# A change to a kernel

A Trainium2 kernel in Tile. Each change is traced through the code before it is run; then its result is given, and at the end why.

## The inputs

From the reference program:

~~~python
D_MODEL = 1024
BATCH = 1
SEQ = 256
DEPTH = 2
CTX_LEN = 256
GRID_W = 64
CONV_DIM = 512
CONV_K = 31
NA_HEADS = 8
HEAD_DIM = 64
NA_DIM = NA_HEADS * HEAD_DIM
NA_KH_MAX = 8
NA_KW = 16
ROPE_THETA = 10000.0
FFN_DIM = 2816
FFN_CONV_K = 3
N_BRANCH = 2
EPS = 1e-6
GLU_END = 2 * CONV_DIM
QKV_END = GLU_END + 3 * NA_DIM
IN_DIM = QKV_END + N_BRANCH * D_MODEL
N_MIXERS = 2
SB_HEADS = 16
SB_HEAD_DIM = D_MODEL // SB_HEADS
Q_BLOCK = 128
D_RNN = (D_MODEL * 5) // 4
LRU_BLOCKS = 10
LRU_BLOCK_W = D_RNN // LRU_BLOCKS
CONV_W = 4
LRU_C = 8.0
D_FF = ((8 * D_MODEL // 3 + 127) // 128) * 128
N_SUB = 3
MACARON_W = 0.5
N_SB_LAYERS = (DEPTH + 1) // 2
N_LRU_LAYERS = DEPTH // 2
_drawn_inputs = setup_inputs
def setup_inputs(seed=0):
    out = dict(first_inputs(seed))
    for name, value in second_inputs(seed + 1).items():
        if name != "x":
            out[name + "_2"] = value
    return out
def setup_inputs(seed=0):
    import zlib
    import numpy as np
    out = dict(_drawn_inputs(seed))
    spreads = {}
    factors = {'norm1_g': 8.0,
     'conv_dw_b': 6.096,
     'conv_ln_g': 8.0,
     'conv_ln_b': 8.0,
     'na_rpb': 8.0,
     'norm2_g': 5.443,
     'ffn_dw_b': 4.849,
     'lru_b_r_2': 7.524,
     'lru_b_i_2': 3.331,
     'final_norm_g_2': 2.803}
    for name, (base, spread) in spreads.items():
        noise = np.random.default_rng([zlib.crc32(name.encode()), seed]).standard_normal(out[name].shape)
        drawn = base * np.exp(spread * noise) if base else spread * noise
        out[name] = jnp.asarray(drawn.astype(out[name].dtype))
    for name, factor in factors.items():
        out[name] = (out[name] * factor).astype(out[name].dtype)
    return out
~~~

## The kernel

This version passes the check below. Parts that the changes do not touch are left out, as marked.

~~~python
import math
from contextlib import ExitStack
import numpy as np
import concourse.bass as bass
import concourse.tile as tile
from concourse import mybir
from concourse._compat import with_exitstack
F32 = mybir.dt.float32
F32R = mybir.dt.float32r
AF = mybir.ActivationFunctionType
ALU = mybir.AluOpType
AX = mybir.AxisListType
P = 128
D = 1024
T = 256
KD = 8
FFN = 2816
KF = 22
CK = 31
CPAD = 15
UW = T + 2 * CPAD
RNN = 1280
KR = 10
EPS = 1e-6
NEG = -1.0e30
N_HALVES = 562
FILL_NS = 15000
LZ = 4
LE = 4
# ... lines 30 to 35 left out
C_ID, C_ONE, C_R, C_U, C_TRI, C_COS, C_SIN = 0, 128, 256, 384, 512, 640, 896
NC_COLS = 1152
_VEC = [
    ("c", 8), ("c_ctx", 8), ("c_2", 8),
    ("b_ada", 96), ("mod_b", 144),
    ("norm1_g", 16), ("norm2_g", 16), ("final_norm_g", 8),
    ("norm_g_2", 48), ("final_norm_g_2", 8),
    ("conv_dw", 248), ("conv_dw_b", 8), ("conv_ln_g", 8), ("conv_ln_b", 8),
# ... lines 44 to 46 left out
VO = {}
# ... lines 48 to 51 left out
NV_COLS = _o
class Weights:
    AHEAD_LOAD = 2
    AHEAD_SPLIT = 2
    on_dve = 0
    def __init__(self, nc, pool_raw, pool_hl, dram):
        self.nc, self.pr, self.ph, self.dram = nc, pool_raw, pool_hl, dram
        self.pos = 0
        self.order = []
        self.raw = {}
        self.hl = {}
        self.n_load = 0
        self.n_head = 0
        self.n_split = 0
        self.heads = {}
    def load_to(self, i):
        while self.n_load <= min(i, N_HALVES - 1):
            t = self.pr.tile([P, 1024], F32, tag="raw", name="raw")
            self.nc.sync.dma_start(out=t, in_=self.dram[self.n_load])
            self.raw[self.n_load] = t
            self.n_load += 1
    def head_to(self, i):
        while self.n_head <= min(i, N_HALVES - 1):
            self.load_to(self.n_head)
            h = self.ph.tile([P, 1024], F32R, tag="whi", name="whi", bufs=4)
            if self.on_dve and self.n_head % self.on_dve == 0:
                self.nc.vector.tensor_copy(h, self.raw[self.n_head])
            else:
                self.nc.scalar.copy(h, self.raw[self.n_head])
            self.heads[self.n_head] = h
            self.n_head += 1
    def split_to(self, i):
        while self.n_split <= min(i, N_HALVES - 1):
            self.head_to(self.n_split + 1)
            r = self.raw.pop(self.n_split)
            h = self.heads.pop(self.n_split)
            l = self.ph.tile([P, 1024], F32R, tag="wlo", name="wlo")
            self.nc.vector.tensor_tensor(l, r, h.bitcast(F32), op=ALU.subtract)
            self.hl[self.n_split] = (h, l)
            self.n_split += 1
            self.load_to(self.n_split + self.AHEAD_LOAD - 1)
    def block(self, key, r0, c0, n=1):
        half, o = divmod(self.pos, 8)
        assert o + n <= 8
        self.split_to(half + self.AHEAD_SPLIT)
        if o == 0:
            self.hl.pop(half - 1, None)
        h, l = self.hl[half]
        self.order.append((key, r0, c0, n))
        self.pos += n
        s = slice(o * P, (o + n) * P)
        return h[:, s], l[:, s]
@with_exitstack
def two_block_kernel(ctx: ExitStack, tc: tile.TileContext, order, xT_d, ctxT_d, wst, mv, vec_d, cst_d, rpb_d, wri_d, out_d):
    nc = tc.nc
    V, S, PE, G = nc.vector, nc.scalar, nc.tensor, nc.gpsimd
    one = ctx.enter_context(tc.tile_pool(name="one", bufs=1))
    praw = ctx.enter_context(tc.tile_pool(name="praw", bufs=3))
    phl = ctx.enter_context(tc.tile_pool(name="phl", bufs=3))
    pada = ctx.enter_context(tc.tile_pool(name="pada", bufs=4))
    ptmp = ctx.enter_context(tc.tile_pool(name="ptmp", bufs=8))
    psml = ctx.enter_context(tc.tile_pool(name="psml", bufs=6))
    pslot = ctx.enter_context(tc.tile_pool(name="pslot", bufs=1))
    pps = ctx.enter_context(tc.tile_pool(name="pps", bufs=5, space=bass.MemoryType.PSUM))
    cst = one.tile([P, NC_COLS], F32, name="cst")
    vec = one.tile([P, NV_COLS], F32, name="vec")
    xT = one.tile([P, KD, 2 * T], F32, name="xT")
    csil = one.tile([P, 24], F32, name="csil")
    crep = one.tile([P, 2, KD, 2, 16], F32, name="crep")
    mod = one.tile([P, 30 + 12, KD], F32, name="mod")
    eps_c = one.tile([P, 1], F32, name="eps_c")
    am = one.tile([P, 16, KD], F32, name="am")
    ident, ones = cst[:, C_ID:C_ID + P], cst[:, C_ONE:C_ONE + P]
    rmat, umat = cst[:, C_R:C_R + P], cst[:, C_U:C_U + P]
    cos_t, sin_t = cst[:, C_COS:C_COS + T], cst[:, C_SIN:C_SIN + T]
    def vcol(name, i, n=1):
        return vec[:, VO[name] + i:VO[name] + i + n]
    class Slots:
        def __init__(self, first, w, dt=F32):
            self.first, self.w, self.dt, self.t = first, w, dt, {}
        def __getitem__(self, i):
            per = 512 // self.w
            s = i // per
            if self.first + s >= 24:
                if not self.t:
                    self.t[0] = wide()
                return self.t[0][:, i * self.w:i * self.w + self.w]
            if s not in self.t:
                n = f"s{self.first + s}"
                self.t[s] = pslot.tile([P, 512], self.dt, tag=n, name=n)
            o = i % per * self.w
            return self.t[s][:, o:o + self.w]
    def wide():
        return pslot.tile([P, 2288], F32, tag="wide", name="wide")
    def tmp(w=512, dt=F32):
        return ptmp.tile([P, 512], dt, tag="tmp", name="tmp")[:, :w]
    def psum():
        return pps.tile([P, 512], F32, tag="ps", name="ps")
    def po():
        return pps.tile([P, 512], F32, tag="po", name="po", bufs=1)
    h_hi = h_lo = pbig = None
    ssq = one.tile([P, 2 * T], F32, name="ssq")
    rstd = one.tile([P, 2 * T], F32, name="rstd")
    def open_block(stack, n_tok):
        nonlocal h_hi, h_lo, pbig
        b = n_tok // T
        p = stack.enter_context(tc.tile_pool(name=f"blk{b}", bufs=1))
        h_hi = p.tile([P, KD, 2 * T + 2], F32R, name=f"h_hi{b}")
        h_lo = p.tile([P, KD, 2 * T], F32R, name=f"h_lo{b}")
        pbig = stack.enter_context(tc.tile_pool(name=f"pbig{b}", bufs=2))
    W = Weights(nc, praw, phl, wst)
    order.append(W)
    mvq = []
    bg = []
    def pump(ns):
        while ns > 0 and bg:
            try:
                cost = next(bg[0])
            except StopIteration:
                bg.pop(0)
                continue
            if not cost:
                break
            ns -= cost
    def finish(g):
        for _ in g:
            pass
        for lst in (bg, mvq):
            if g in lst:
                lst.remove(g)
    ada_loaded = {}
    ada_next = [2 * KD]
    def ada_first():
        for g in range(2):
            for k in range(KD):
                for h in range(2):
                    n = (g * KD + k) * 2 + h
                    if n < 24:
                        t = pslot.tile([P, 512], F32, tag=f"s{n}", name=f"s{n}")
                    elif n < 28:
                        if n == 24:
                            wd = wide()
                        t = wd[:, 512 * (n - 24):512 * (n - 23)]
                    else:
                        t = tmp()
                    nc.sync.dma_start(out=t, in_=mv[g, k, :, 512 * h:512 * h + 512])
                    ada_loaded[g * KD + k, h] = t
    def ada_load(n):
        while ada_next[0] < min(n, 30 * KD):
            g, k = divmod(ada_next[0], KD)
            t = pada.tile([P, 1024], F32, tag="ada", name="ada")
            nc.sync.dma_start(out=t, in_=mv[g, k])
            for h in range(2):
                ada_loaded[ada_next[0], h] = t[:, 512 * h:512 * h + 512]
            ada_next[0] += 1
    def matvec(g, cset, jobs):
        q = pps.tile([P, 512], F32, tag="mv", name="mv", bufs=2)
        for k in range(0, KD, 2):
            n = g * KD + k
            if g > 1:
                ada_load(n + 4)
            for e in range(2):
                for h in range(2):
                    r = 64 * h + 32 * e
                    PE.matmul(
                        q[r:r + 32, :], lhsT=crep[:, cset, k + e].rearrange("p a b -> p (a b)"),
                        rhs=ada_loaded.pop((n + e, h)), start=k == 0, stop=k == KD - 2,
                    )
            if g > 1:
                ada_load(n + 6)
            yield 900
        while fin:
            finalize()
        rows = pada.tile([P, 512], F32, tag="rows", name="rows", bufs=1)
        S.copy(rows, q)
        fin.append((g, rows, jobs))
    def finalize():
        g, rows, jobs = fin.pop(0)
        q = psum()
        for j in range(4):
            PE.transpose(q[:, j * P:j * P + P], rows[:, j * P:j * P + P], ident)
        qv = q.rearrange("p (j h e x) -> p h e j x", j=4, h=2, e=2)
        for v, slot, bcol in jobs:
            m = mod[:, slot, :].rearrange("p (h j) -> p h j", h=2)
            b = vec[:, bcol:bcol + KD].rearrange("p (h j) -> p h j", h=2)
            V.tensor_tensor(m, qv[:, :, 0, :, 16 * v], b, op=ALU.add)
            V.tensor_tensor(m, qv[:, :, 1, :, 16 * v], m, op=ALU.add)
    fin = []
    mv_tasks = {}
    for l in range(2):
        for j in range(6):
            jobs = [(0, l * 6 + j, VO["b_ada"] + 48 * l + 8 * j)]
            if l == 0 or j < 2:
                jobs.append((1, 30 + (j if l == 0 else 6 + j), VO["b_ada"] + 48 * l + 8 * j))
            mv_tasks[l * 6 + j] = matvec(l * 6 + j, 0, jobs)
    for l in range(2):
        for j in range(9):
            s = 12 + 9 * l + j
            mv_tasks[s] = matvec(s, 1, [(0, s, VO["mod_b"] + 72 * l + 8 * j)])
    def fill(steps):
        while steps > 0 and mvq:
            try:
                if next(mvq[0]):
                    steps -= 1
            except StopIteration:
                mvq.pop(0)
    hooks = []
    deferred = []
    now = [0]
    since = [0]
    def after(n, fn):
        deferred.append((now[0] + n, fn))
    def run_deferred():
        for d in [d for d in deferred if d[0] <= now[0]]:
            deferred.remove(d)
            d[1]()
    def finish_deferred():
        while deferred:
            now[0] += 1
            run_deferred()
    def tick(pe_ns):
        now[0] += 1
        run_deferred()
        if fin:
            finalize()
        if hooks:
            try:
                next(hooks[0])
            except StopIteration:
                hooks.pop(0)
        since[0] += pe_ns
        if since[0] > FILL_NS:
            since[0] -= FILL_NS
            fill(1)
    def drain_hooks():
        while hooks:
            tick(0)
    def need(*slots):
        for s in slots:
            finish(mv_tasks[s])
            while any(f[0] <= s for f in fin):
                finalize()
    ss_last = [None]
    def ss_add(k, t0, t1):
        x = xT[:, k, t0:t1]
        if k == 0:
            S.activation(ssq[:, t0:t1], x, AF.Square)
        elif k == KD - 1:
            ss_last[0] = tmp(t1 - t0)
            S.activation(ss_last[0], x, AF.Square)
        else:
            q = tmp(t1 - t0)
            S.activation(q, x, AF.Square)
            V.tensor_tensor(ssq[:, t0:t1], ssq[:, t0:t1], q, op=ALU.add)
    def rsqrt(y, q, n, width):
        S.activation(y, q, AF.Abs_reciprocal_sqrt, scale=1.0 / width, bias=eps_c)
        v, t = tmp(n), tmp(n)
        V.tensor_scalar(v, q, -0.5 / width, -0.5 * EPS, op0=ALU.mult, op1=ALU.add)
        V.tensor_tensor(t, y, y, op=ALU.mult)
        V.tensor_tensor(t, t, v, op=ALU.mult)
        V.scalar_tensor_tensor(y, t, 1.5, y, op0=ALU.add, op1=ALU.mult)
    def rstd_of(t0, t1, steps=3):
        n = t1 - t0
        fill(1)
        q = psum()
        PE.matmul(q[:, :n], lhsT=ones, rhs=ssq[:, t0:t1], start=True, stop=False)
        PE.matmul(q[:, :n], lhsT=ones, rhs=ss_last[0], start=False, stop=True)
        fill(steps - 1)
        rsqrt(rstd[:, t0:t1], q[:, :n], n, D)
    lazy = []
    def norm_split(segs):
        assert not lazy
        g = norm_tiles(segs)
        lazy.extend([lambda: next(g, None)] * (KD + 1))
    def norm_tiles(segs):
        rests = []
        def rest(k, t0, t1, hp, s):
            V.scalar_tensor_tensor(
                h_lo[:, k, t0:t1], hp, s, h_hi[:, k, t0:t1].bitcast(F32), op0=ALU.add, op1=ALU.subtract
            )
        for k in range(KD):
            for t0, t1, a, sh in segs:
                hp = tmp(t1 - t0)
                V.scalar_tensor_tensor(
                    hp, xT[:, k, t0:t1], a[:, k:k + 1], rstd[:, t0:t1], op0=ALU.mult, op1=ALU.mult
                )
                s = sh[:, k:k + 1]
                S.activation(h_hi[:, k, t0:t1], hp, AF.Identity, bias=s)
                if len(rests) == len(segs):
                    rest(*rests.pop(0))
                rests.append((k, t0, t1, hp, s))
            if k < KD - 1:
                yield
        yield
        for r in rests:
            rest(*r)
    early = []
    n_early = [0]
    def norm_early(sc, sh, g):
        slot = 4 + 2 * (n_early[0] % 2)
        n_early[0] += 1
        a = scaled(slot, sc, g)
        hi, lo = h_hi[:, :, 2 * T], h_hi[:, :, 2 * T + 1]
        S.copy(hi, sh)
        V.tensor_tensor(lo, sh, hi.bitcast(F32), op=ALU.subtract)
        early.append((a, sh))
    def early_tile(k):
        a = early[0][0][:, k:k + 1]
        hi = h_hi[:, k, T:2 * T]
        S.activation(hi, xT[:, k, :T], AF.Copy, scale=a)
        V.scalar_tensor_tensor(h_lo[:, k, T:2 * T], xT[:, k, :T], a, hi.bitcast(F32), op0=ALU.mult, op1=ALU.subtract)
    def proj_early(key, cols, n, evac, pump_ns, n_early=8):
        def mm(q, k, c):
            wh, wl = W.block(key, k * P, c)
            PE.matmul(q[:, :T + 2], lhsT=wh, rhs=h_hi[:, k, T:], start=k == 0, stop=False)
            PE.matmul(q[:, :T], lhsT=wh, rhs=h_lo[:, k, T:], start=False, stop=False)
            PE.matmul(q[:, :T + 2], lhsT=wl, rhs=h_hi[:, k, T:], start=False, stop=k == KD - 1)
        def late(q, r):
            b = psml.tile([P, 1], F32, tag="eb", name="eb")
            V.tensor_reduce(b, q[:, T:T + 2], axis=AX.X, op=ALU.add)
            V.tensor_tensor(r, q[:, :T], rstd[:, :T], op=ALU.mult)
            return b
        part = cols[:4]
        qs = [psum() for _ in part]
        for k in range(KD):
            if k == 2:
                rstd_of(0, T, 0)
                norm_split([(0, T) + early.pop()])
            if k >= LZ and lazy:
                lazy.pop(0)()
            for q, c in zip(qs, part):
                mm(q, k, c)
        er = pbig.tile([P, 4, T], F32, tag="pt", name="pt")
# ... lines 385 to 387 left out
        def evacs():
            for t in todo:
                evac(*t)
                yield
        hooks.append(evacs())
        for j, c in enumerate(cols[4:n_early]):
            q = psum()
            for k in range(KD):
                mm(q, k, c)
                if k % LE == 2 and lazy:
                    lazy.pop(0)()
            tick(2600)
            r = tmp(T)
            evac(c, r, late(q, r))
        while lazy:
            lazy.pop(0)()
        proj(key, cols[n_early:], range(KD), hrhs(0, T), T, evac, pump_ns)
    def scaled(slot, sc, g):
        a = am[:, slot]
        V.scalar_tensor_tensor(a, sc, 1.0, g, op0=ALU.add, op1=ALU.mult)
        return a
    def mm3(q, wb, rh, rl, start, stop):
        wh, wl = wb
        PE.matmul(q, lhsT=wh, rhs=rh, start=start, stop=False)
        PE.matmul(q, lhsT=wh, rhs=rl, start=False, stop=False)
        PE.matmul(q, lhsT=wl, rhs=rh, start=False, stop=stop)
    def proj(key, cols, ks, rhs, n, evac, pump_ns, r0=0, group=1):
        i = 0
        while i < len(cols):
            part = cols[i:i + group]
            i += len(part)
            ns = len(part) * len(ks) * 3 * n * 0.425
            qs = [psum() for _ in part]
            for j, k in enumerate(ks):
                for _ in range(2 if j == 0 else 1):
                    if lazy:
                        lazy.pop(0)()
                for q, c in zip(qs, part):
                    rh, rl = rhs(k)
                    mm3(q[:, :n], W.block(key, r0 + k * P, c), rh, rl, j == 0, j == len(ks) - 1)
                if group > 1 and not lazy:
                    pump(pump_ns * group / len(ks))
            if group == 1:
                pump(pump_ns)
            for c, q in zip(part, qs):
                evac(c, q)
            tick(ns)
            group = 1
    def hrhs(t0, t1):
        return lambda k: (h_hi[:, k, t0:t1], h_lo[:, k, t0:t1])
    def split_out(hi, lo, src):
        S.copy(hi, src)
        after(1, lambda: V.tensor_tensor(lo, src, hi.bitcast(F32), op=ALU.subtract))
    def seg_view(ap, ns):
        return ap.rearrange("p (s t) -> p s t", s=ns)
    def mixer1(l, first_group):
        n_tok = 2 * T if l == 0 else T
        ns = n_tok // T
        pz = 2500 if l == 0 else PZ1
        key = ("w_in", l)
        upad = wide()[:, :4 * ns * UW].rearrange("p (i s t) -> p i s t", s=ns, t=UW)
        cacc = Slots(0, n_tok)
        qT, kT, vt = Slots(4, 512), Slots(8, 512), Slots(12, 512)
        a_hi, a_lo = Slots(16, n_tok, F32R), Slots(20, n_tok, F32R)
        c_hi, c_lo = Slots(12, n_tok, F32R), Slots(0, n_tok, F32R)
        m_st, m_lo, m_hi = Slots(4, n_tok), Slots(4 if l == 0 else 8, n_tok, F32R), Slots(16, n_tok, F32R)
        for z in (slice(0, CPAD), slice(CPAD + T, UW)):
            V.memset(upad[:, :, :, z], 0.0)
        pend = {}
        glu_done = [0]
        def glu_evac(c, q):
            if c < 512:
                pend[c] = q
                return
            sg = tmp(n_tok)
            S.activation(sg, q[:, :n_tok], AF.Sigmoid)
            i = (c - 512) // P
            V.tensor_tensor(
                upad[:, i, :, CPAD:CPAD + T], seg_view(pend.pop(c - 512)[:, :n_tok], ns), seg_view(sg, ns), op=ALU.mult
            )
            glu_done[0] += 1
        def conv_task():
            for i in range(0, 4, 2):
                while i + 2 > glu_done[0]:
                    yield 0
                for t in range(CK):
                    for j in (i, i + 1):
# ... lines 475 to 482 left out
        cols = [c for i in range(4) for c in (P * i, 512 + P * i)]
        conv = conv_task()
        bg.insert(0, conv)
        proj(key, cols, range(KD), hrhs(0, n_tok), n_tok, glu_evac, pz, group=4 if first_group else 1)
        def rope(dst):
            yield
            rp = psum()
            PE.matmul(rp[:, :T], lhsT=rmat, rhs=dst, start=True, stop=True)
            t1 = tmp(T)
            V.tensor_tensor(t1, rp[:, :T], sin_t, op=ALU.mult)
            t2 = tmp(T)
            V.tensor_tensor(t2, dst, cos_t, op=ALU.mult)
            V.tensor_tensor(dst, t1, t2, op=ALU.add)
        def q_evac(c, q):
            i = (c - 1024) // P
            S.activation(qT[i][:, :n_tok], q[:, :n_tok], AF.Copy, scale=0.125)
            hooks.append(rope(qT[i][:, :T]))
        def k_evac(c, q):
            i = (c - 1536) // P
            S.copy(kT[i], q)
            hooks.append(rope(kT[i][:, :T]))
# ... lines 504 to 525 left out
        def load_bias(n):
            if n < 8:
                tag = ("s18", "s22", "s19", "s23")[n % 4]
                bias[n] = pslot.tile([P, 512], F32, tag=tag, name=tag)
                _, i, qc = units[n]
                nc.sync.dma_start(
                    out=bias[n].rearrange("p (e t) -> p e t", e=2),
                    in_=rpb_d[l, 2 * i:2 * i + 2, qc].rearrange("e p t -> p e t"),
                )
        def scores(u):
# ... lines 536 to 551 left out
            for q in qs:
                mx = psml.tile([P, 1], F32, tag="mx", name="mx")
                V.tensor_reduce(mx, q[:, :w], axis=AX.X, op=ALU.max, negate=True)
                mxs.append(mx)
            for e, q in enumerate(qs):
                p = tmp(w)
                sm = psml.tile([P, 1], F32, tag="sm", name="sm", bufs=8)
                S.activation(p, q[:, :w], AF.Exp, bias=mxs[e], accum_out=sm)
                probs[u, e] = p, sm
        def scale(u):
            rcs = []
            for e in range(2):
                rc = psml.tile([P, 1], F32, tag="rc", name="rc")
                V.reciprocal(rc, probs[u, e][1])
                rcs.append(rc)
            p = probs[u, 0][0]
            S.activation(p, p, AF.Copy, scale=rcs[0])
            p = probs[u, 1][0]
            V.tensor_scalar(p, p, rcs[1], None, op0=ALU.mult)
        def turn(u):
            kind, i, qc = u
            for e in range(2):
                p, _ = probs.pop((u, e))
                q = psum()
                for c in range(4 if kind == 0 else 2):
                    PE.transpose(q[:, c * P:c * P + P], p[:, c * P:c * P + P], ident)
                turned[u, e] = q
        def keep(u):
            kind, i, qc = u
            nch = 4 if kind == 0 else 2
            for e in range(2):
                q = turned.pop((u, e))
                if qc == 0:
                    pts[kind, i, e] = pbig.tile([P, 4, T], F32, tag="pt", name="pt")
                copy = S.copy if e == 0 else V.tensor_copy
                copy(pts[kind, i, e][:, :nch, qc * P:qc * P + P], q[:, :nch * P].rearrange("p (c q) -> p c q", q=P))
# ... lines 588 to 620 left out
        def gate_evac(c, q):
            S.activation(gt[(c - 2560) // P % len(gt)], q[:, :n_tok], AF.Sigmoid)
        def na_evac(c, q):
            j = c // P
            V.tensor_tensor(m_st[j], q[:, :n_tok], gt[j % 4], op=ALU.mult)
# ... lines 626 to 631 left out
            def chan_sum(src):
                t = tmp(n_tok)
                V.tensor_tensor(t, src(0), src(1), op=ALU.add)
                V.tensor_tensor(t, t, src(2), op=ALU.add)
                V.tensor_tensor(t, t, src(3), op=ALU.add)
                return t
# ... lines 638 to 668 left out
        def cv_evac(c, q):
            j = c // P
            t = tmp(n_tok)
            V.tensor_tensor(t, q[:, :n_tok], gt[j], op=ALU.mult)
            t2 = tmp(n_tok)
            V.tensor_tensor(t2, t, m_st[j], op=ALU.add)
            split_out(m_hi[j], m_lo[j], t2)
# ... lines 676 to 690 left out
    def residual(gates):
        def evac(c, q):
            j = c // P
            for t0, t1, g in gates:
                V.scalar_tensor_tensor(
                    xT[:, j, t0:t1], q[:, t0:t1], g[:, j:j + 1], xT[:, j, t0:t1], op0=ALU.mult, op1=ALU.add
                )
            ss_add(j, gates[0][0], gates[-1][1])
            if early:
                early_tile(j)
        return evac
    def conv_ffn(l):
        n_tok = 2 * T if l == 0 else T
# ... lines 704 to 707 left out
        def buffer():
            if l == 0:
                return tmp(n_tok)
            if not ring:
                wd = wide()
                ring.extend(wd[:, T * i:T * i + T] for i in range(8))
                more = Slots(22, T)
                ring.extend(more[i] for i in range(4))
            ring.append(ring.pop(0))
            return ring[-1]
        u_hi = u_lo = None
        pend = {}
        def up_evac(c, q, bias=None):
            nonlocal u_hi, u_lo
            i = c // P
# ... lines 723 to 729 left out
            def taps():
                tv, qv = seg_view(t, ns), seg_view(q[:, :n_tok], ns)
                V.scalar_tensor_tensor(
                    tv[:, :, 1:], qv[:, :, :T - 1], w[0], tv[:, :, 1:], op0=ALU.mult, op1=ALU.add
                )
                V.scalar_tensor_tensor(
                    tv[:, :, :T - 1], qv[:, :, 1:], w[2], tv[:, :, :T - 1], op0=ALU.mult, op1=ALU.add
                )
# ... lines 738 to 745 left out
            def gate():
                S.activation(t, t, AF.Silu)
                if late:
                    after(1, product)
                else:
                    product()
            def product():
                V.tensor_tensor(t, t, a, op=ALU.mult)
            def split():
                split_out(uh[(i - 22) % nk], ul[(i - 22) % nk], t)
# ... lines 756 to 776 left out
            def down_evac(c, q):
                if hf == 22 // nk - 1:
                    return res(c, q)
                j = c // P
                for t0, t1, g in gates:
                    V.scalar_tensor_tensor(
                        xT[:, j, t0:t1], q[:, t0:t1], g[:, j:j + 1], xT[:, j, t0:t1], op0=ALU.mult, op1=ALU.add
                    )
# ... lines 785 to 788 left out
    def sub_mod(l, j, what):
        return mod[:, 12 + 9 * l + 3 * j + what]
    def sub_norm(l, j):
        need(12 + 9 * l + 3 * j, 12 + 9 * l + 3 * j + 1)
        norm_early(sub_mod(l, j, 1), sub_mod(l, j, 0), vcol("norm_g_2", (l * 3 + j) * 8, 8))
    def next_norm(l, j):
        if (l, j) != (1, 2):
            sub_norm(l + (j == 2), (j + 1) % 3)
    def sub_gate(l, j, half):
        need(12 + 9 * l + 3 * j + 2)
        next_norm(l, j)
        g = am[:, 5]
        if half:
            V.tensor_scalar(g, sub_mod(l, j, 2), 1.0, 0.5, op0=ALU.add, op1=ALU.mult)
        else:
            V.tensor_scalar(g, sub_mod(l, j, 2), 1.0, None, op0=ALU.add)
        return [(0, T, g)]
    def swiglu(l, j, f):
        u_hi, u_lo = Slots(0, T, F32R), Slots(11, T, F32R)
        pend = {}
        def up_evac(c, q, bias=None):
            i = c // P
            if i < 22:
# ... lines 812 to 821 left out
        cols = [c for i in range(22) for c in (P * i, P * (22 + i))]
# ... lines 823 to 827 left out
    def stick_breaking(l, j):
# ... lines 829 to 832 left out
        def q_evac(c, q, bias):
            V.tensor_scalar(qT[c // P], q, bias, 0.125, op0=ALU.add, op1=ALU.mult)
        def k_evac(c, q):
            S.copy(kT[(c - D) // P], q[:, :T])
# ... lines 837 to 840 left out
        wd = wide()
        big = [pbig.tile([P, 4, T], F32, tag="pt", name="pt") for _ in range(2)]
# ... lines 843 to 864 left out
        def stage_m(i):
            sp = sps[i % 3].rearrange("p (a t) -> p a t", t=T)
            V.scalar_tensor_tensor(sp, zt[i % 3], 0.0, sp, op0=ALU.max, op1=ALU.add)
        def heads(ap):
            return ap.rearrange("p (e t) -> p e t", e=2)
        def stage_b(i):
            sp, z = sps[i % 3], zt[i % 3]
            qa, qb = psum(), psum()
            PE.matmul(qa, lhsT=umat, rhs=sp[:, :512], start=True, stop=True)
            PE.matmul(heads(qa)[:, :, P:], lhsT=ones, rhs=sp[:, 512:], start=False, stop=True, skip_group_check=True)
            PE.matmul(qb[:, :T], lhsT=umat, rhs=sp[:, 512:], start=True, stop=True)
            da, db = dt[i % 2][0], dt[i % 2][1][:, :T]
            V.tensor_tensor(heads(da), z[:, :2], heads(qa), op=ALU.subtract)
            V.tensor_tensor(db, z[:, 2], qb[:, :T], op=ALU.subtract)
            S.activation(da, da, AF.Exp)
            S.activation(db, db, AF.Exp)
            ws[i] = da, db
        def stage_c(i):
            o = psum()
            da, db = ws.pop(i)
            cs = [slice(64 * ((2 * i + e) % 4), 64 * ((2 * i + e) % 4) + 64) for e in range(2)]
            for e in range(2):
                PE.matmul(o[halves[e], :T], lhsT=vt[i // 2][:, cs[e]], rhs=da[:, T * e:T * e + T], start=True, stop=True)
            for e in range(2):
                PE.matmul(o[halves[e], P:T], lhsT=vt[4 + i // 2][:, cs[e]], rhs=db[:, P * e:P * e + P],
                          start=False, stop=True, skip_group_check=True)
            split_out(o_hi[i], o_lo[i], o[:, :T])
        def v_part(part):
            qs = [psum() for _ in range(2)]
            for k in range(KD):
                wh, wl = W.block(key, k * P, 2048 + 256 * part, 2)
                for c in range(2):
                    tk = slice(P * c, P * c + P)
                    PE.matmul(qs[c][:, :T], lhsT=h_hi[:, k, tk], rhs=wh, start=k == 0, stop=False)
                    PE.matmul(qs[c][:, :T], lhsT=h_lo[:, k, tk], rhs=wh, start=False, stop=False)
                    PE.matmul(qs[c][:, :T], lhsT=h_hi[:, k, tk], rhs=wl, start=False, stop=k == KD - 1)
                pump(200)
            for c in range(2):
                S.copy(vt[4 * c + part], qs[c][:, :T])
        for e in range(4):
            v_part(e)
# ... lines 906 to 919 left out
        res = residual(sub_gate(l, j, False))
        proj(("sb_w_o_2", 0), [P * i for i in range(KD)], range(KD), lambda k: (o_hi[k], o_lo[k]),
             T, res, 900, group=4)
    def lambda_rates():
        lam = vcol("lru_lambda", 0, KR)
        sc = [psml.tile([P, KR], F32, tag=f"lam{i}", name=f"lam{i}", bufs=1) for i in range(5)]
        e, t, t2, a, s8 = sc
        V.tensor_scalar(t, lam, -1.0, None, op0=ALU.mult)
        V.tensor_tensor(t2, lam, t, op=ALU.min)
        S.activation(e, t2, AF.Exp)
        V.tensor_scalar(t2, e, 2.0, None, op0=ALU.add)
        V.reciprocal(t2, t2)
        V.tensor_tensor(e, e, t2, op=ALU.mult)
        V.tensor_tensor(t2, e, e, op=ALU.mult)
        V.memset(a, 1.0 / 19)
        for c in (17, 15, 13, 11, 9, 7, 5, 3, 1):
            V.tensor_tensor(a, a, t2, op=ALU.mult)
            V.tensor_scalar(a, a, 1.0 / c, None, op0=ALU.add)
        V.tensor_tensor(a, a, e, op=ALU.mult)
        V.tensor_scalar(a, a, 2.0, None, op0=ALU.mult)
        V.scalar_tensor_tensor(a, t, 0.0, a, op0=ALU.max, op1=ALU.add)
        V.tensor_scalar(s8, a, -8.0, None, op0=ALU.mult)
        V.tensor_scalar(a, a, 8.0, None, op0=ALU.mult)
        p8 = a
        return s8, p8
    def rglru(l, j):
        xc, rg, ig, gt = Slots(0, T), Slots(5, T), Slots(10, T), Slots(15, T)
        wd = wide()
        wri = Slots(20, 512)
        for n in range(4):
            nc.sync.dma_start(out=wri[n], in_=wri_d[:, 512 * n:512 * n + 512])
        nc.sync.dma_start(out=wd[:, :512], in_=wri_d[:, 2048:])
        hxs = [wd[:, 512 + 260 * i:771 + 260 * i] for i in range(6)]
        def wri_block(n):
            t = wri[n // 4] if n < 16 else wd
            return t[:, n % 4 * P:n % 4 * P + P]
        y_hi, y_lo = Slots(0, T, F32R), Slots(5, T, F32R)
        key = ("lru_w_in_2", 0)
        for i in range(6):
            V.memset(hxs[i][:, :3], 0.0)
        def xb_evac(c, q, bias=0.0):
# ... lines 961 to 963 left out
            x = xc[i]
            S.activation(x, hx[:, 0:T], AF.Identity, scale=vcol("lru_conv_w", i), bias=vcol("lru_conv_b", i))
            def taps():
                for tap in range(1, 4):
                    V.scalar_tensor_tensor(
                        x, hx[:, tap:tap + T], vcol("lru_conv_w", tap * KR + i), x, op0=ALU.mult, op1=ALU.add
                    )
            after(1, taps)
            after(3, lambda: gates_of(i))
        def gates_of(i):
            q = psum()
            PE.matmul(q[:, :T], lhsT=wri_block(i), rhs=xc[i], start=True, stop=True)
            PE.matmul(q[:, T:], lhsT=wri_block(KR + i), rhs=xc[i], start=True, stop=True)
            S.activation(rg[i], q[:, :T], AF.Sigmoid, bias=vcol("lru_b_r", i))
            S.activation(ig[i], q[:, T:], AF.Sigmoid, bias=vcol("lru_b_i", i))
            G.tensor_tensor(ig[i], ig[i], xc[i], op=ALU.mult)
        proj_early(key, [RNN + P * i for i in range(KR)], T, xb_evac, 600)
        drain_hooks()
        finish_deferred()
        def decay(i):
            S.activation(xc[i], rg[i], AF.Exp, scale=s8[:, i:i + 1])
            S.activation(rg[i], rg[i], AF.Tanh, scale=p8[:, i:i + 1])
            t = tmp(T)
            G.tensor_tensor(t, xc[i], xc[i], op=ALU.mult)
            after(1, lambda: V.scalar_tensor_tensor(rg[i], t, 1.0, rg[i], op0=ALU.add, op1=ALU.mult))
        def scan(i):
            V.tensor_tensor(ig[i], ig[i], rg[i], op=ALU.mult)
            V.tensor_tensor_scan(ig[i], xc[i], ig[i], initial=0.0, op0=ALU.mult, op1=ALU.add)
        def output(i, src):
            t = tmp(T)
            S.activation(t, src, AF.Gelu_apprx_tanh)
            y = tmp(T)
            def product():
                V.tensor_tensor(y, t, ig[i], op=ALU.mult)
                split_out(y_hi[i], y_lo[i], y)
            after(1, product)
        def gate_evac(c, q):
            i = c // P
            if i < 8:
                S.copy(gt[i], q[:, :T])
            if i < 5:
                decay(2 * i)
                decay(2 * i + 1)
            elif i < 7:
                for n in range(5 * (i - 5), 5 * (i - 4)):
                    S.activation(rg[n], rg[n], AF.Sqrt)
                    after(1, lambda n=n: scan(n))
            elif i == 7:
                for n in range(4):
                    output(n, gt[n])
            elif i == 8:
                for n in range(4, 8):
                    output(n, gt[n])
                output(8, q[:, :T])
            else:
                output(9, q[:, :T])
        W.on_dve = 2
        proj(key, [P * i for i in range(KR)], range(KD), hrhs(0, T), T, gate_evac, 0)
        W.on_dve = 0
        res = residual(sub_gate(l, j, False))
        finish_deferred()
        proj(("lru_w_out_2", 0), [P * i for i in range(KD)], range(KR), lambda k: (y_hi[k], y_lo[k]),
             T, res, 900, group=4)
    with tc.manual_schedule(), ExitStack() as blocks:
        open_block(blocks, 2 * T)
        nc.sync.dma_start(out=vec, in_=vec_d)
        ada_first()
        nc.scalar.dma_start(out=xT[:, :, :T], in_=xT_d)
        nc.scalar.dma_start(out=xT[:, :, T:], in_=ctxT_d)
        nc.scalar.dma_start(out=cst, in_=cst_d)
        V.memset(eps_c, EPS)
        ada_load(2 * KD + 4)
        W.load_to(W.AHEAD_LOAD - 1)
        S.activation(csil, vec[:, :24], AF.Silu)
        for i, o in ((0, 0), (1, 8)):
            V.tensor_copy(crep[:, 0, :, i, :], csil[:, o:o + KD].unsqueeze(2).to_broadcast([P, KD, 16]))
            V.tensor_copy(crep[:, 1, :, i, :], csil[:, 16:24].unsqueeze(2).to_broadcast([P, KD, 16]))
        for k in range(KD):
            ss_add(k, 0, 2 * T)
        s8, p8 = lambda_rates()
        for l in range(2):
            need(l * 6, l * 6 + 1)
            if l == 0:
                mvq.extend(mv_tasks[s] for s in range(2, 30))
            n1 = vcol("norm1_g", 8 * l, 8)
            cs = 30 + 6 * l
            segs = [
                (0, T, scaled(0, mod[:, l * 6 + 1], n1), mod[:, l * 6]),
                (T, 2 * T, scaled(1, mod[:, cs + 1], n1), mod[:, cs]),
            ]
            rstd_of(0, 2 * T)
            if l == 0:
                norm_split(segs)
            else:
                norm_split(segs[:1])
                hooks.append(norm_tiles(segs[1:]))
            mixer1(l, True)
            conv_ffn(l)
        blocks.close()
        open_block(blocks, T)
        rstd_of(0, T)
        sub_norm(0, 0)
        for k in range(KD):
            V.scalar_tensor_tensor(
                xT[:, k, :T], xT[:, k, :T], vcol("final_norm_g", k), rstd[:, :T], op0=ALU.mult, op1=ALU.mult
            )
            ss_add(k, 0, T)
            early_tile(k)
        for l in range(2):
            swiglu(l, 0, 0)
            (stick_breaking if l == 0 else rglru)(l, 1)
            swiglu(l, 2, 1)
        rstd_of(0, T)
        for k in range(KD):
            o = tmp(T)
            V.scalar_tensor_tensor(
                o, xT[:, k, :T], vcol("final_norm_g_2", k), rstd[:, :T], op0=ALU.mult, op1=ALU.mult
            )
            nc.sync.dma_start(out=out_d[k], in_=o)
        assert W.pos == 8 * N_HALVES, W.pos
def _constants():
    c = np.zeros((P, NC_COLS), np.float32)
    i = np.arange(P)
    c[:, C_ID:C_ID + P] = np.eye(P)
    c[:, C_ONE:C_ONE + P] = 1.0
    first = (i % 32) < 16
    for p in range(P):
        if first[p]:
            c[p + 16, C_R + p] = -1.0
        else:
            c[p - 16, C_R + p] = 1.0
    c[:, C_U:C_U + P] = i[:, None] >= i[None, :]
    c[:, C_TRI:C_TRI + P] = i[:, None] < i[None, :]
    t = np.arange(T)
    inv = np.float32(10000.0) ** (-np.arange(0, 32, 2, dtype=np.float32) / np.float32(32))
    pos = np.stack([t // 64, t % 64]).astype(np.float32)
    ang = (pos[(i // 32) % 2] * inv[i % 16][:, None].astype(np.float32)).astype(np.float32)
    c[:, C_COS:C_COS + T] = np.cos(ang.astype(np.float64))
    c[:, C_SIN:C_SIN + T] = np.sin(ang.astype(np.float64))
    return c
def _rpb(rpb):
    t = np.arange(T)
    r, c = t // 64, t % 64
    start = np.clip(c - 8, 0, 48)
    inside = (c[None, :] >= start[:, None]) & (c[None, :] < start[:, None] + 16)
    dr = r[None, :] - r[:, None] + 7
    dc = np.clip(c[None, :] - c[:, None] + 15, 0, 30)
    out = np.where(inside, rpb[:, :, dr, dc], np.float32(NEG))
    return np.ascontiguousarray(out.reshape(2, 8, 2, P, T))
def kernel(**inputs):
    import concourse.bacc as _bacc
    import concourse.tile as _tile
    from concourse.bass_utils import run_bass_kernel_spmd as _run
    a = {k: np.asarray(v) for k, v in inputs.items()}
    src = {
        "c": a["c"], "c_ctx": a["c_ctx"], "c_2": a["c_2"], "b_ada": a["b_ada"], "mod_b": a["mod_b_2"],
        "norm1_g": a["norm1_g"], "norm2_g": a["norm2_g"], "final_norm_g": a["final_norm_g"],
        "norm_g_2": a["norm_g_2"], "final_norm_g_2": a["final_norm_g_2"], "conv_dw": a["conv_dw"],
        "conv_dw_b": a["conv_dw_b"], "conv_ln_g": a["conv_ln_g"], "conv_ln_b": a["conv_ln_b"],
        "ffn_dw": a["ffn_dw"], "ffn_dw_b": a["ffn_dw_b"], "lru_conv_w": a["lru_conv_w_2"],
        "lru_conv_b": a["lru_conv_b_2"], "lru_b_r": a["lru_b_r_2"], "lru_b_i": a["lru_b_i_2"],
        "lru_lambda": a["lru_lambda_2"],
    }
    vec = np.concatenate([src[n].reshape(w, P).T for n, w in _VEC], axis=1)
    mv = np.concatenate([
        a["w_ada"].reshape(2, KD, P, 6, D).transpose(0, 3, 1, 2, 4).reshape(12, KD, P, D),
        a["mod_w_2"].reshape(2, KD, P, 9, D).transpose(0, 3, 1, 2, 4).reshape(18, KD, P, D),
    ])
    wri = np.concatenate([a["lru_w_r_2"][0], a["lru_w_i_2"][0]]).transpose(1, 0, 2).reshape(P, 20 * P)
    arrays = {
        "xT": a["x"][0].T.reshape(KD, P, T).transpose(1, 0, 2), "ctxT": a["ctx"][0].T.reshape(KD, P, T).transpose(1, 0, 2),
        "wst": None, "mv": mv, "vec": vec, "cst": _constants(), "rpb": _rpb(a["na_rpb"]), "wri": wri,
    }
    shapes = {n: (N_HALVES, P, 1024) if v is None else v.shape for n, v in arrays.items()}
    nc = _bacc.Bacc("TRN2", target_bir_lowering=False, num_devices=1)
    args = [nc.dram_tensor(f"in_{n}", s, F32, kind="ExternalInput").ap() for n, s in shapes.items()]
    args.append(nc.dram_tensor("out_0", (KD, P, T), F32, kind="ExternalOutput").ap())
    order = []
    with _tile.TileContext(nc) as tc:
        two_block_kernel(tc, order, *args)
    def mat(key):
        w = a[key[0]]
        for i in key[1:]:
            w = w[i]
        return w
    mats = {}
    wst = np.empty((N_HALVES, P, 8, P), np.float32)
    pos = 0
    for key, r0, c0, n in order[0].order:
        if key not in mats:
            mats[key] = mat(key)
        half, o = divmod(pos, 8)
        wst[half, :, o:o + n, :] = mats[key][r0:r0 + P, c0:c0 + n * P].reshape(P, n, P)
        pos += n
    arrays["wst"] = wst.reshape(N_HALVES, P, 1024)
    feed = {f"in_{n}": np.ascontiguousarray(v) for n, v in arrays.items()}
    r = _run(nc, [feed], core_ids=[0])
    got = r.results[0]["out_0"]
    return np.ascontiguousarray(got.reshape(D, T).T).reshape(1, T, D)
~~~

## The check

Each version is built for the chip and then run in the instruction-level simulator with its race detector on. The run must end, and the outputs must be finite and agree with the reference within bounds. A version can fail by a data race, a semaphore race, a deadlock, NaN or inf, wrong values, a read of memory that it has not written, or a refusal by the build. The simulator fills memory that was never written with NaN and refuses most reads of bytes that still belong to an earlier tile. Tile gives a tile its slot at its first write; tiles of one tag take their slots in the order in which the code first writes them, while other ready work may be reordered; a deadlock over slots is found when the kernel is built.

## Change 1, to the kernel above

~~~diff
--- before.py
+++ after.py
@@ -102,7 +102,7 @@
         s = slice(o * P, (o + n) * P)
         return h[:, s], l[:, s]
 @with_exitstack
-def two_block_kernel(ctx: ExitStack, tc: tile.TileContext, order, xT_d, ctxT_d, wst, mv, vec_d, cst_d, rpb_d, wri_d, out_d):
+def two_block_kernel(ctx: ExitStack, tc: tile.TileContext, order, xT_d, ctxT_d, wst, mv0, mv, vec_d, cst_d, rpb_d, wri_d, out_d):
     nc = tc.nc
     V, S, PE, G = nc.vector, nc.scalar, nc.tensor, nc.gpsimd
     one = ctx.enter_context(tc.tile_pool(name="one", bufs=1))
@@ -111,6 +111,7 @@
     pada = ctx.enter_context(tc.tile_pool(name="pada", bufs=4))
     ptmp = ctx.enter_context(tc.tile_pool(name="ptmp", bufs=8))
     psml = ctx.enter_context(tc.tile_pool(name="psml", bufs=6))
+    pbig = ctx.enter_context(tc.tile_pool(name="pbig", bufs=2))
     pslot = ctx.enter_context(tc.tile_pool(name="pslot", bufs=1))
     pps = ctx.enter_context(tc.tile_pool(name="pps", bufs=5, space=bass.MemoryType.PSUM))
     cst = one.tile([P, NC_COLS], F32, name="cst")
@@ -149,16 +150,10 @@
         return pps.tile([P, 512], F32, tag="ps", name="ps")
     def po():
         return pps.tile([P, 512], F32, tag="po", name="po", bufs=1)
-    h_hi = h_lo = pbig = None
     ssq = one.tile([P, 2 * T], F32, name="ssq")
     rstd = one.tile([P, 2 * T], F32, name="rstd")
-    def open_block(stack, n_tok):
-        nonlocal h_hi, h_lo, pbig
-        b = n_tok // T
-        p = stack.enter_context(tc.tile_pool(name=f"blk{b}", bufs=1))
-        h_hi = p.tile([P, KD, 2 * T + 2], F32R, name=f"h_hi{b}")
-        h_lo = p.tile([P, KD, 2 * T], F32R, name=f"h_lo{b}")
-        pbig = stack.enter_context(tc.tile_pool(name=f"pbig{b}", bufs=2))
+    h_hi = one.tile([P, KD, 2 * T + 2], F32R, name="h_hi")
+    h_lo = one.tile([P, KD, 2 * T], F32R, name="h_lo")
     W = Weights(nc, praw, phl, wst)
     order.append(W)
     mvq = []
@@ -181,26 +176,68 @@
                 lst.remove(g)
     ada_loaded = {}
     ada_next = [2 * KD]
-    def ada_first():
-        for g in range(2):
-            for k in range(KD):
-                for h in range(2):
-                    n = (g * KD + k) * 2 + h
-                    if n < 24:
-                        t = pslot.tile([P, 512], F32, tag=f"s{n}", name=f"s{n}")
-                    elif n < 28:
-                        if n == 24:
-                            wd = wide()
-                        t = wd[:, 512 * (n - 24):512 * (n - 23)]
-                    else:
-                        t = tmp()
-                    nc.sync.dma_start(out=t, in_=mv[g, k, :, 512 * h:512 * h + 512])
-                    ada_loaded[g * KD + k, h] = t
+    first_tiles = {}
+    def first_load(c):
+        for k in range(KD):
+            n = c * KD + k
+            if n < 4:
+                if n == 0:
+                    first_tiles["wide"] = wide()
+                t = first_tiles["wide"][:, 512 * n:512 * n + 512]
+            elif n < 28:
+                t = pslot.tile([P, 512], F32, tag=f"s{n - 4}", name=f"s{n - 4}")
+            else:
+                if n % 2 == 0:
+                    first_tiles["ada"] = pada.tile([P, 1024], F32, tag="ada", name="ada")
+                t = first_tiles["ada"][:, 512 * (n % 2):512 * (n % 2) + 512]
+            nc.sync.dma_start(out=t, in_=mv0[c, k])
+            first_tiles[c, k] = t
+    def first_product(c):
+        q = pps.tile([P, 512], F32, tag="mv", name="mv", bufs=2)
+        for k in range(KD):
+            r = 32 * (k % 4)
+            PE.matmul(
+                q[r:r + 32, :], lhsT=crep[:, 0, k].rearrange("p a b -> p (a b)"),
+                rhs=first_tiles.pop((c, k)), start=k < 4, stop=k >= 4,
+            )
+        rows = pada.tile([P, 512], F32, tag="rows", name="rows", bufs=1)
+        S.copy(rows, q)
+        return rows
+    def first_finish(c, rows):
+        q = psum()
+        for j in range(4):
+            PE.transpose(q[:, j * P:j * P + P], rows[:, j * P:j * P + P], ident)
+        cols = slice(2 * c, 2 * c + 2)
+        b = vcol("b_ada", 0, 16).rearrange("p (s k) -> p s k", s=2)[:, :, cols]
+        for v, slot in ((0, 0), (1, 30)):
+            m = mod[:, slot:slot + 2, cols]
+            V.tensor_reduce(
+                m, q.rearrange("p (s k e x) -> p s k e x", s=2, k=2, e=4)[:, :, :, :, 16 * v], axis=AX.X, op=ALU.add
+            )
+            V.tensor_tensor(m, m, b, op=ALU.add)
+            V.scalar_tensor_tensor(
+                am[:, v, cols], m[:, 1], 1.0, vcol("norm1_g", 2 * c, 2), op0=ALU.add, op1=ALU.mult
+            )
+    def first_norm():
+        tiles = norm_tiles([(0, T, am[:, 0], mod[:, 0]), (T, 2 * T, am[:, 1], mod[:, 30])])
+        next(tiles)
+        yield
+        for c in range(1, 4):
+            next(tiles)
+            yield
+            first_finish(c, first_product(c))
+            yield
+            next(tiles)
+        yield
+        next(tiles)
+        ada_load(2 * KD + 4)
+        yield
+        next(tiles, None)
     def ada_load(n):
         while ada_next[0] < min(n, 30 * KD):
             g, k = divmod(ada_next[0], KD)
             t = pada.tile([P, 1024], F32, tag="ada", name="ada")
-            nc.sync.dma_start(out=t, in_=mv[g, k])
+            nc.sync.dma_start(out=t, in_=mv[g - 2, k])
             for h in range(2):
                 ada_loaded[ada_next[0], h] = t[:, 512 * h:512 * h + 512]
             ada_next[0] += 1
@@ -208,8 +245,7 @@
         q = pps.tile([P, 512], F32, tag="mv", name="mv", bufs=2)
         for k in range(0, KD, 2):
             n = g * KD + k
-            if g > 1:
-                ada_load(n + 4)
+            ada_load(n + 4)
             for e in range(2):
                 for h in range(2):
                     r = 64 * h + 32 * e
@@ -217,8 +253,7 @@
                         q[r:r + 32, :], lhsT=crep[:, cset, k + e].rearrange("p a b -> p (a b)"),
                         rhs=ada_loaded.pop((n + e, h)), start=k == 0, stop=k == KD - 2,
                     )
-            if g > 1:
-                ada_load(n + 6)
+            ada_load(n + 6)
             yield 900
         while fin:
             finalize()
@@ -239,7 +274,7 @@
     fin = []
     mv_tasks = {}
     for l in range(2):
-        for j in range(6):
+        for j in range(0 if l else 2, 6):
             jobs = [(0, l * 6 + j, VO["b_ada"] + 48 * l + 8 * j)]
             if l == 0 or j < 2:
                 jobs.append((1, 30 + (j if l == 0 else 6 + j), VO["b_ada"] + 48 * l + 8 * j))
@@ -1024,43 +1059,43 @@
         finish_deferred()
         proj(("lru_w_out_2", 0), [P * i for i in range(KD)], range(KR), lambda k: (y_hi[k], y_lo[k]),
              T, res, 900, group=4)
-    with tc.manual_schedule(), ExitStack() as blocks:
-        open_block(blocks, 2 * T)
-        nc.sync.dma_start(out=vec, in_=vec_d)
-        ada_first()
+    with tc.manual_schedule():
+        nc.sync.dma_start(out=vec[:, :24], in_=vec_d[:, :24])
+        first_load(0)
         nc.scalar.dma_start(out=xT[:, :, :T], in_=xT_d)
         nc.scalar.dma_start(out=xT[:, :, T:], in_=ctxT_d)
         nc.scalar.dma_start(out=cst, in_=cst_d)
+        nc.scalar.dma_start(out=vec[:, 24:], in_=vec_d[:, 24:])
         V.memset(eps_c, EPS)
-        ada_load(2 * KD + 4)
-        W.load_to(W.AHEAD_LOAD - 1)
         S.activation(csil, vec[:, :24], AF.Silu)
         for i, o in ((0, 0), (1, 8)):
             V.tensor_copy(crep[:, 0, :, i, :], csil[:, o:o + KD].unsqueeze(2).to_broadcast([P, KD, 16]))
             V.tensor_copy(crep[:, 1, :, i, :], csil[:, 16:24].unsqueeze(2).to_broadcast([P, KD, 16]))
+        W.load_to(0)
+        first_load(1)
+        W.load_to(1)
+        first_load(2)
+        W.load_to(2)
+        first_load(3)
         for k in range(KD):
             ss_add(k, 0, 2 * T)
+        rows = first_product(0)
+        rstd_of(0, 2 * T)
+        first_finish(0, rows)
         s8, p8 = lambda_rates()
+        mvq.extend(mv_tasks[s] for s in range(2, 30))
         for l in range(2):
-            need(l * 6, l * 6 + 1)
             if l == 0:
-                mvq.extend(mv_tasks[s] for s in range(2, 30))
-            n1 = vcol("norm1_g", 8 * l, 8)
-            cs = 30 + 6 * l
-            segs = [
-                (0, T, scaled(0, mod[:, l * 6 + 1], n1), mod[:, l * 6]),
-                (T, 2 * T, scaled(1, mod[:, cs + 1], n1), mod[:, cs]),
-            ]
-            rstd_of(0, 2 * T)
-            if l == 0:
-                norm_split(segs)
+                g = first_norm()
+                lazy.extend([lambda: next(g, None)] * (KD + 1))
             else:
-                norm_split(segs[:1])
-                hooks.append(norm_tiles(segs[1:]))
+                need(6, 7)
+                n1 = vcol("norm1_g", 8, 8)
+                rstd_of(0, 2 * T)
+                norm_split([(0, T, scaled(0, mod[:, 7], n1), mod[:, 6])])
+                hooks.append(norm_tiles([(T, 2 * T, scaled(1, mod[:, 37], n1), mod[:, 36])]))
             mixer1(l, True)
             conv_ffn(l)
-        blocks.close()
-        open_block(blocks, T)
         rstd_of(0, T)
         sub_norm(0, 0)
         for k in range(KD):
@@ -1129,10 +1164,11 @@
         a["w_ada"].reshape(2, KD, P, 6, D).transpose(0, 3, 1, 2, 4).reshape(12, KD, P, D),
         a["mod_w_2"].reshape(2, KD, P, 9, D).transpose(0, 3, 1, 2, 4).reshape(18, KD, P, D),
     ])
+    mv0 = a["w_ada"][0, :, :2 * D].reshape(KD, P, 2, 4, 256).transpose(3, 0, 1, 2, 4).reshape(4, KD, P, 512)
     wri = np.concatenate([a["lru_w_r_2"][0], a["lru_w_i_2"][0]]).transpose(1, 0, 2).reshape(P, 20 * P)
     arrays = {
         "xT": a["x"][0].T.reshape(KD, P, T).transpose(1, 0, 2), "ctxT": a["ctx"][0].T.reshape(KD, P, T).transpose(1, 0, 2),
-        "wst": None, "mv": mv, "vec": vec, "cst": _constants(), "rpb": _rpb(a["na_rpb"]), "wri": wri,
+        "wst": None, "mv0": mv0, "mv": mv[2:], "vec": vec, "cst": _constants(), "rpb": _rpb(a["na_rpb"]), "wri": wri,
     }
     shapes = {n: (N_HALVES, P, 1024) if v is None else v.shape for n, v in arrays.items()}
     nc = _bacc.Bacc("TRN2", target_bir_lowering=False, num_devices=1)
~~~

### Trace

1. The diff, hunk by hunk.
- Signature: `mv0` added between `wst` and `mv`.
- Pools: `pbig` is opened once with `bufs=2`; `h_hi`, `h_lo` move to pool `one`; `open_block` goes.
- `ada_first` becomes `first_load`, `first_product`, `first_finish`, `first_norm`. They touch tags `wide`, `s0`..`s23`, `ada`, `rows`, `mv`, `ps`, and write `mod` slots 0, 1, 30, 31 and `am` slots 0, 1.
- `ada_load` reads `mv[g - 2, k]`; `matvec` loses its `g > 1` tests; `mv_tasks` starts at 2.
- Main body: new load order, `vec` loaded in two parts, the first norm driven by 9 lazy calls of `first_norm`, blocks removed.
- Host: `mv0` is built and `mv[2:]` passed.

2. Host layout. Does chunk `c` hold the right columns? `reshape(KD, P, 2, 4, 256).transpose(3, 0, 1, 2, 4)` gives, for chunk `c`, 256 shift columns, then 256 scale columns: channel tiles 2c and 2c+1 of each. The dict order `xT, ctxT, wst, mv0, mv, vec, cst, rpb, wri` matches the signature. `ada_next` starts at 16, so `g - 2` runs 0..27 over the 28 remaining matrices. These agree.

3. Arithmetic of `first_product` and `first_finish`. `r = 32 * (k % 4)`; k=0..3 start the four quadrants and k=4..7 add to them. The Trainium skill's PSUM page makes the cleared region bank × 32-partition quadrant, so the four groups in one bank stay apart. After the transposes the free index is 128·j + 32·e + 16·v + x with j = 2s + kk. The view `(s k e x)` has x=32, index `16 * v`, and reduces over e. The result [P,2,2] matches `m`, and the bias view matches too. `am[:, v, cols]` takes `m[:, 1]`, the scale. Correct.

4. Slots of the first loads. n=0..3 lie in `wide`, 4..27 in `s0`..`s23`, 28..31 in two `ada` tiles. `first_product(0)` reads `wide` before `mixer1` takes `wide()` for `upad`. The later products come within the first group of `mixer1`'s first `proj`, before `glu_evac` and the slot writers printed after it. `ada_load(20)` wants four `ada` tiles: two are fresh, and the other two were read by `first_product(3)`, issued earlier. `W.load_to(2)` fills the three `raw` buffers exactly. None of this jams.

5. PSUM. The first `proj` group holds four `ps` tiles; `first_finish` takes the fifth of `bufs=5`, and its readers follow directly. `mv` has two. Space: the two blocks had the same tile sizes and were not open together, so moving them to one pool leaves the peak alike.

6. The lazy sequence: does it keep ahead of the matmuls? In `norm_tiles`, call number m issues tile m-1. The `h_lo` write of a tile is put off: `if len(rests) == len(segs): rest(*rests.pop(0))` runs only while the next tile is being made. So `h_lo[:, k]` is written by the call that makes tile k+1, and `h_lo[:, 7]` by a ninth call, after the last `yield`.

7. `first_norm` by resumption:
- 1: tile 0.
- 2: tile 1 (writes `h_lo` 0).
- 3: `first_finish(1, ...)`, no tile.
- 4: tiles 2 and 3 (the end of trip c=1, then the start of c=2; writes `h_lo` 1, 2).
- 5: `first_finish(2, ...)`.
- 6: tiles 4, 5 (`h_lo` 3, 4).
- 7: `first_finish(3, ...)`.
- 8: tile 6 (`h_lo` 5), then the `yield` after the loop.
- 9: tile 7 (`h_lo` 6), `ada_load`, `yield`.
- 10: `next(tiles, None)`, which would write `h_lo` 7.
Ten resumptions are needed.

8. The consumer: `for _ in range(2 if j == 0 else 1)` pops two at j=0 and one at each later j, before the `mm3` calls of that k. Hence k+2 resumptions precede the matmuls of k. With plain `norm_tiles`, k+2 calls have made tile k+1 and written `h_lo[:, k]`; the ninth, at k=7, writes `h_lo` 7. That is exact, with no slack.

9. With `first_norm`: k=0 has 2 resumptions and `h_lo` 0 is written. k=1 has 3; the third only finishes chunk 1. `mm3` then issues `PE.matmul(q, lhsT=wh, rhs=rl, ...)` with `rl = h_lo[:, 1, 0:512]`, which only resumption 4 writes. Could anything earlier have written it? `h_lo` is a fresh tile of pool `one`. Its writers are `rest` and `early_tile`; `early_tile` and the second layer's norm come later. `mixer1` issues only the `upad` memsets before this `proj`. So no write precedes the read in program order, and Tile can make no dependency on a producer that comes afterwards; it would only order the later write behind the read.

10. The other trips: k=2 (4 resumptions) is good; k=3 reads `h_lo` 3 before resumption 6; k=5 and k=6 are likewise one short. At k=7 `h_lo` 7 is unwritten.

11. Is the tenth resumption made elsewhere? `lazy.extend([lambda: next(g, None)] * (KD + 1))` makes nine calls, and nothing else calls `g`. The final `rest` calls for tile 7 never happen in this norm, so the remaining columns of `w_in`, which read the same `h_lo`, also take unwritten `h_lo[:, 7]`.

12. Remaining places. `fill` cannot run a `matvec` before `ada_load(20)`: `mvq` is extended after the first `rstd_of`, and `tick` follows the whole first group. `vec[:, 24:]` has its own DMA, traced before `lambda_rates` reads it. The left-out lines of `conv_task` and others do not bear on this path.

13. Weighing: the one fault found is the lost pace of `first_norm` against `proj`, certain on every schedule. The first `w_in` group at k=1 should read SBUF bytes of `h_lo` that nothing has written. Those bytes are NaN in the simulator, so NaN in PSUM would follow if the read itself is not reported. The forecast is failure by a read of never-written memory.

Verdict before the run: it reads memory that it has not written, or goes out of bounds (chance of passing: 4 in 100).

### Result

The version read memory that it had not written, or went out of bounds.

~~~text
RuntimeError: Attempt to read data for sbuf tensor h_lo_93 (id: 17) accessed memory that's uninitialized
~~~

## Trying a fix

Steps 7 to 11 found it: the tensor `h_lo_93` of the message is the `h_lo` tile of pool `one`. `first_norm` needs ten resumptions but gets nine, each due one `next(tiles)`; the repair must make call m in resumption m, with `first_finish(c, ...)` before tile 2c.

~~~diff
--- before.py
+++ after.py
@@ -225,9 +225,8 @@
         for c in range(1, 4):
             next(tiles)
-            yield
             first_finish(c, first_product(c))
             yield
             next(tiles)
-        yield
+            yield
         next(tiles)
         ada_load(2 * KD + 4)
~~~

Resumption m now makes tile m-1 and writes `h_lo` m-2; the ninth writes `h_lo` 7, just what `proj` needs. Chunks 1, 2 and 3 finish in resumptions 2, 4 and 6, before tiles 2, 4 and 6. PSUM still needs five `ps` tiles, and `ada_load` in resumption 8 follows `first_product(3)`. What remains is a second fault hidden behind the first read, perhaps in left-out lines; the counts make that unlikely. Chance of passing: 93 in 100.

The patched version passed the check.

The pass confirms that restoring one `next(tiles)` per resumption closes the read, and shows no second fault behind it; the patched version was not run on a chip. The patch cures the fault and keeps the whole change. It gives up only the separate resumptions for `first_finish`, which now shares resumptions 2, 4 and 6 with tiles 1, 3 and 5.

## Why change 1 failed

The deciding rule comes from the order of the code: a write traced after its reader cannot supply it. Before the change, `norm_split(segs)` advanced `norm_tiles` once per resumption, which matched the pops of `proj` exactly. A chip (not run) would multiply leftover SBUF bytes, so it is harmed too.

The trace in hindsight. Steps 6 to 9 decided it: the deferred `rest`, the resumption table and the k+2 pace. Recounted, resumptions 1 to 10 and the short trips 1, 3, 5, 6 and 7 hold.

The result settles step 13's doubt: the read itself is reported, before any NaN. The patched version's pass also agrees with steps 2 to 5 on layout, slots and PSUM, which it keeps. Step 11 named the missing tenth resumption; the patched version needs only nine. Step 12 set aside left-out lines without resting the verdict on them.

To carry over. When a generator that feeds a consumer at a fixed pace is wrapped in another with extra yields, tabulate for each consumer trip which tiles are written by then, deferred writes included, and compare total resumptions with the calls queued.
